# A change to a kernel

A Trainium2 kernel in raw Bass. Each change is traced through the code before it is run; then its result is given, and at the end why.

## The inputs

From the reference program:

~~~python
D_MODEL = 1024
BATCH = 1
SEQ = 256
DEPTH = 1
HEAD_DIM = 64
N_HEADS_MOBA = 8
N_HEADS_SB = 8
MOBA_WIDTH = N_HEADS_MOBA * HEAD_DIM
SB_WIDTH = N_HEADS_SB * HEAD_DIM
N_BRANCHES = 2
IN_WIDTH = 3 * MOBA_WIDTH + 3 * SB_WIDTH + N_BRANCHES * D_MODEL
MOBA_BLOCK = 256
MOBA_TOPK = 3
MOBA_Q_CHUNK = 16
SB_Q_BLOCK = 128
D_FF = 2816
CONV_WIDTH = 3
REL_BUCKETS = 32
REL_MAX_DIST = 128
NORM_EPS = 1e-6
NEG_INF = -1e30
DEPTH_2 = 2
GRID_W = 64
CTX_LEN = 256
EPS = 1e-6
A_WIDTH = D_MODEL // 2
A_CONV_W = 31
B_GROUPS = 4
B_WIDTH = D_MODEL // 2
B_GROUP_DIM = B_WIDTH // B_GROUPS
C_WIDTH = D_MODEL // 2
C_CONV_W = 3
N_Q_HEADS = (D_MODEL // 2) // HEAD_DIM
N_KV_HEADS = max(N_Q_HEADS // 4, 1)
Q_GROUP = N_Q_HEADS // N_KV_HEADS
ATT_WIDTH = N_Q_HEADS * HEAD_DIM
KV_WIDTH = N_KV_HEADS * HEAD_DIM
WINDOW = 128
BLOCK = 128
ROPE_BASE = 10000.0
NEG_INF_2 = -1e30
EVEN_IN = 3 * A_WIDTH + 2 * B_WIDTH
EVEN_MIX = A_WIDTH + B_WIDTH
ODD_MIX = C_WIDTH + ATT_WIDTH
def setup_inputs(seed=0):
    out = dict(first_inputs(seed))
    for name, value in second_inputs(seed + 1).items():
        if name != "x":
            out[name + "_2"] = value
    return out
def setup_inputs(seed=0):
    import zlib
    import numpy as np
    out = dict(_drawn_inputs(seed))
    spreads = {}
    factors = {'b_conv': 4.628,
     'ctx_2': 16.248,
     'c_ctx_2': 7.575,
     'e_norm_2': 8.0,
     'e_b_mod_2': 5.238,
     'e_a_conv_b_2': 8.0,
     'e_a_ln_g_2': 8.0,
     'e_a_ln_b_2': 8.0,
     'e_a_pw_b_2': 8.0,
     'o_norm_2': 7.673,
     'o_b_mod_2': 3.637,
     'o_sink_2': 8.0,
     'final_norm_2': 8.43}
    for name, (base, spread) in spreads.items():
        noise = np.random.default_rng([zlib.crc32(name.encode()), seed]).standard_normal(out[name].shape)
        drawn = base * np.exp(spread * noise) if base else spread * noise
        out[name] = __import__('jax').numpy.asarray(drawn.astype(out[name].dtype))
    for name, factor in factors.items():
        out[name] = (out[name] * factor).astype(out[name].dtype)
    return out
~~~

## The kernel

This version passes the check below. Parts that the changes do not touch are left out, as marked.

~~~python
import numpy as np
from contextlib import ExitStack
import concourse.bass as bass
from concourse import mybir
F32 = mybir.dt.float32
F32R = mybir.dt.float32r
BF16 = mybir.dt.bfloat16
ALU = mybir.AluOpType
ACT = mybir.ActivationFunctionType
AX_X = mybir.AxisListType.X
P = 128
T = 256
D = 1024
KT = D // P
HD = 64
NH = 8
FF_STEPS = 11
CHUNK = 2048
RAW = 4
SPL = 3
# ... lines 21 to 24 left out
LIN_QKV, LIN_GATE, LIN_BR, LIN_OUT, LIN_FFN = 0, 12, 20, 24, 28
LIN_EIN = LIN_FFN + 3 * FF_STEPS
LIN_PW = LIN_EIN + 10
LIN_EOUT = LIN_PW + 1
LIN_OIN = LIN_EOUT + 4
LIN_OOUT = LIN_OIN + 13
# ... lines 31 to 34 left out
AS_LOADED = 3
N_MOD = 48
LIN_OPEN = 1
LAST_PARTS = ((0, 3), (3, 6), (6, 8))
ADA_SC_M, ADA_SH_M, ADA_GT_M, ADA_SH_F, ADA_SC_F, ADA_GT_F = 0, 1, 8, 12, 16, 20
E_SC, E_SH, E_GT, O_SC, O_SH, O_GT = 24, 28, 32, 36, 40, 44
CONV_W = 31
HALF_TAPS = 16
# ... lines 43 to 49 stand in the diff
    return "lo_done", j + 1 - AS_LOADED - sum(i < j for i in BY_DMA)
def ffn_up(c):
    return LIN_FFN + (0 if c == 0 else 3 * c - 1 if c < FF_STEPS - 1 else 28)
def ffn_down(c):
    return LIN_FFN + (4 + 3 * c if c < FF_STEPS - 3 else 22 + c)
def stream_order():
    order = [("mod", m) for m in range(MOD_FIRST)]
    m = MOD_FIRST
    for j in range(AS_LOADED, LIN_BR + 3):
        order += [("lin", j)]
        n = int(j > AS_LOADED) + int(j == LIN_GATE - 1) if j < LIN_GATE else 0 if j == LIN_GATE else 2 if j in (LIN_GATE + 2, LIN_GATE + 4) else int(j <= LIN_BR + 1)
# ... lines 61 to 66 left out
    for j in range(LIN_FFN + 1, LIN_EIN):
# ... lines 68 to 70 left out
    for j in range(LIN_EIN, N_LIN):
        n = 2 if j == LIN_EOUT + 4 else int(j in (LIN_EIN + 2, LIN_EIN + 3) or LIN_EOUT < j < LIN_EOUT + 4 or LIN_OIN + 7 <= j < LIN_OIN + 11)
# ... lines 73 to 100 left out
def build(nc, xs_d, cond_d, vec_d, rel_d, w_d, fw_d, c0_d, c1_d, c2_d, c3_d, diff_d, out_d):
    ctx = ExitStack()
    with ctx:
# ... lines 104 to 106 left out
        def sem(name):
            if name not in sems:
                sems[name] = ctx.enter_context(nc.semaphore(name))
            return sems[name]
        raw = sb("raw", [P, RAW, CHUNK])
        w_hi = sb("w_hi", [P, SPL, CHUNK], F32R)
        w_lo = sb("w_lo", [P, SPL, CHUNK], F32R)
# ... lines 114 to 127 left out
        cond = sb("cond", [P, 2, D])
        arena = sb("arena", [P, 10496])
# ... lines 130 to 134 left out
        proj = arena[:, 0:6144].rearrange("p (c n) -> p c n", n=512)
        gate = arena[:, 6144:10240]
        cond_ada = gate[:, 3072:4096]
        cond_row, ones_row = arena[0:1, 0:D], arena[0:1, D:D + P]
        onehot = gate[0:33, 2048:2432]
        urow = gate[0:8, 2432:2816]
        norm_tmp = att[:, 0:2048].rearrange("p (k n) -> p k n", n=T)
        gain_sq = arena[:, 4096:6144].rearrange("p (k n) -> p k n", n=T)
        rstd2 = arena[:, 6144:6400]
# ... lines 144 to 146 left out
        def w_first(j):
            at = (4096, 6144, 2048)[j]
            return arena[:, at:at + CHUNK]
# ... lines 150 to 162 left out
        mix = arena[:, 0:2048]
        mix2 = arena[:, 2048:3072]
        cv = arena[:, 3072:3584].rearrange("p (t n) -> p t n", n=T)
        cg = arena[:, 3584:4096].rearrange("p (t n) -> p t n", n=T)
        gain_rows = arena[:, 6400:7424].rearrange("p (k n) -> p k n", n=P)
        last_x = gain_sq
# ... lines 169 to 177 left out
        u_pad = arena[:, 0:4 * 4 * UW].rearrange("p (t s b n) -> p t s b n", t=4, s=2, b=2)
        UDATA = (8, 7)
        b_val = arena[:, 2304:4352].rearrange("p (t n) -> p t n", n=512)
        sgate = arena[:, 4352:8448].rearrange("p (t n) -> p t n", n=512)
        conv = arena[:, 8448:10496].rearrange("p (t n) -> p t n", n=512)
        ln_tmp = arena[:, 0:2048].rearrange("p (t n) -> p t n", n=512)
        glu = arena[:, 4352:5376].rearrange("p (t n) -> p t n", n=512)
# ... lines 185 to 189 left out
        q_raw = arena[:, 0:1024]
# ... lines 191 to 228 left out
        class Steps:
            def __init__(self, eng, name):
                self.eng, self.sem, self.base = eng, sem(name), 0
            def mark(self, ins):
                self.base += 1
                ins.then_inc(self.sem, 1)
            def value(self):
                return self.base
            def wait(self):
                self.eng.wait_ge(self.sem, self.value())
# ... lines 239 to 254 left out
        def _(sp):
            def load(r, slot, freed=None):
# ... lines 257 to 263 left out
                sp.dma_start(raw[:, slot, :], src).then_inc(sem(f"arrived{slot}"), 16)
# ... lines 265 to 289 left out
        def _(pool):
# ... lines 291 to 297 left out
            for n, j in enumerate(BY_DMA):
                pool.wait_ge(sem("negated"), n + 1)
                if n:
                    pool.wait_ge(sem("lo_added"), 16 * n)
                pool.dma_start(w_lo[:, j % SPL, :].bitcast(F32), raw[:, RAW_OF_LIN[j] % RAW, :],
                               accum_op=ALU.add).then_inc(sem("lo_added"), 16)
        @block.scalar
        def _(act):
            me = Steps(act, "act_steps")
            act.dma_start(cond_row, bass.AP(cond_d.tensor, 0, [[0, 1], [1, D]])).then_inc(sem("cond_loaded"), 16)
            act.dma_start(cond[0:1, :, :], bass.AP(cond_d.tensor, D, [[0, 1], [D, 2], [1, D]])).then_inc(sem("cond_rows"), 16)
            def split(j, slot=None, rslot=None, arrived=None):
                if isinstance(j, int):
                    if j >= N_LIN:
                        return
                    r = RAW_OF_LIN[j]
                    slot, rslot, arrived = j % SPL, r % RAW, 16 * (r // RAW + 1)
                act.wait_ge(sem(f"arrived{rslot}"), arrived)
                if not isinstance(j, int) or j >= SPL + AS_LOADED:
                    act.wait_ge(sem("lin_done"), LIN_OPEN + j - (SPL - 1))
                nc.scalar.copy(w_hi[:, slot, :], raw[:, rslot, :]).then_inc(sem("hi_done"), 1)
                if j in BY_DMA:
                    nc.scalar.activation(w_lo[:, slot, :], raw[:, rslot, :], ACT.Copy, scale=-1.0).then_inc(sem("negated"), 1)
# ... lines 321 to 327 left out
            def square(name, k):
                s = NORMS[name][1]
                nc.scalar.activation(square_tmp(name)[:, k, :], xs[:, s, k, :],
                                     ACT.Square).then_inc(sem(f"sq_{name}"), 1)
            def rstd_of(name):
# ... lines 333 to 336 left out
                me.wait()
# ... lines 338 to 358 left out
            act.dma_start(bass.AP(diff_d.tensor, 3072, [[0, 1], [D, 2], [1, D]]), cond[0:1, :, :]).then_inc(sem("cond_stored"), 16)
# ... lines 360 to 426 left out
            def softplus(p):
# ... lines 428 to 431 left out
                me.wait()
                me.mark(nc.scalar.activation(soft, soft, ACT.Exp, scale=-1.0))
                me.wait()
# ... lines 435 to 443 left out
            for h in range(NH):
                j, p = LIN_GATE + h, h // 2
                if h == 0:
                    act.dma_start(cond[:, :, :], bass.AP(diff_d.tensor, 3072, [[0, P], [D, 2], [1, D]])).then_inc(sem("cond_ready"), 16)
# ... lines 448 to 552 left out
            me.wait()
# ... lines 554 to 565 left out
            for i in range(10):
                split(LIN_EIN + i + 2)
                if i == 0:
                    act.wait_ge(sem("final_sum"), 1)
                    me.mark(nc.scalar.activation(rstd_x, bank[2][:, 0:T], ACT.Ln, bias=EPS_AP, scale=1.0 / D))
                    me.wait()
# ... lines 572 to 578 left out
                act.wait_ge(sem("lin_done"), LIN_OPEN + LIN_EIN + i + 1)
# ... lines 580 to 604 left out
            me.mark(nc.scalar.activation(rstd[:, :], bank[3][:, :], ACT.Ln, bias=EPS_AP, scale=1.0 / 512))
            me.wait()
# ... lines 607 to 609 left out
            for t in range(5):
                if t < 4:
                    act.wait_ge(sem("ln_scaled"), t + 1)
                    me.mark(nc.scalar.activation(conv[:, t, :], conv[:, t, :], ACT.Silu, bias=col("ln_b", t),
# ... lines 614 to 629 left out
            def odd_square(s, k):
                act.wait_ge(sem("eout_evac"), eout_evacuated(k, s))
                square("odd_ctx" if s else "odd_x", k)
# ... lines 633 to 637 left out
            rstd_of("odd_x")
            shift_hi("odd_x")
            split(LIN_OIN + 2)
# ... lines 641 to 644 left out
            for i in range(2):
                act.wait_ge(sem("lin_done"), LIN_OPEN + LIN_OIN + i + 1)
                nc.scalar.copy(q_raw[:, 512 * i:512 * (i + 1)], wide[:, i, :]).then_inc(sem("q_raw"), 1)
            rstd_of("odd_ctx")
            shift_hi("odd_ctx")
            act.wait_ge(sem("k_done"), 1)
            nc.scalar.copy(k_raw, wide[:, 2, 0:T]).then_inc(sem("q_raw"), 1)
            split(LIN_OIN + 3)
            act.wait_ge(sem("k_done"), 2)
            nc.scalar.copy(k_all[:, T:2 * T], bank[3][:, 0:T]).then_inc(sem("kv_evac"), 1)
            split(LIN_OIN + 4)
            act.wait_ge(sem("lin_done"), LIN_OPEN + LIN_OIN + 3)
# ... lines 657 to 663 left out
            def oin_evac(c):
                act.wait_ge(sem("lin_done"), LIN_OPEN + LIN_OIN + 3 + c + 1)
# ... lines 666 to 677 left out
            split(LIN_OIN + 3 + 2)
            oin_evac(0)
            for p in range(W_PAIRS):
                split(LIN_OIN + 4 + p + 2)
# ... lines 682 to 715 left out
            rstd_of("last")
        @block.vector
        def _(dve):
            me = Steps(dve, "dve_steps")
            def mod(m, rslot, arrived, j, slot, both=None, part=None):
                if both is None:
                    both = E_SC <= m < O_GT
                    vecs = ((0, cond_ada),) if m < E_SC else ((0, cond[:, 0, :]), (1, cond[:, 1, :]))[:1 + both]
# ... lines 724 to 730 stand in the diff
                for v, c in vecs:
                    if part == 1 - v:
                        continue
                    if v:
                        if part is None:
# ... lines 736 to 743 stand in the diff
                else:
                    last.then_inc(sem("mod_done"), 1)
            def mods_before(j):
                r, mods = RAW_OF_LIN[j] - 1, []
                while r >= HEAD and ORDER[r][0] == "mod":
                    mods.insert(0, ORDER[r][1])
                    r -= 1
                return mods
            def mod_static(m, j, part=None):
                r = RAW_OF_MOD[m]
                mod(m, r % RAW, 16 * (r // RAW + 1), j, j % SPL, part=part)
            def split(j, slot=None, rslot=None, mod_before=None, done=0):
                if isinstance(j, int):
# ... lines 757 to 768 stand in the diff
                nc.vector.tensor_tensor(w_lo[:, slot, :], raw[:, rslot, :], w_hi[:, slot, :].bitcast(F32),
                                        ALU.subtract).then_inc(sem("lo_done"), 1)
            def coefficients(at, gain, scale_cols):
                nc.vector.scalar_tensor_tensor(coef[:, at:at + 8], scale_cols, 1.0, vec[:, VEC[gain]:VEC[gain] + 8],
                                               ALU.add, ALU.mult).then_inc(sem("coef_ready"), 1)
            batches = []
            def mod_bias(m0, m1):
                one = m0 < E_SC or m0 >= O_GT
# ... lines 777 to 781 left out
                nc.vector.tensor_tensor(dst, dst, bias, ALU.add).then_inc(sem("mod_biased"), 1)
                batches.append(m1)
                dve.wait_ge(sem("mod_biased"), len(batches))
            def norm(name, coefs_before, rstd_of=None, ks=range(KT), between=None):
# ... lines 786 to 790 left out
                for i in range(len(ks) + 2):
                    if i == len(ks) and between:
                        between()
                    if i < len(ks):
                        k = ks[i]
                        nc.vector.scalar_tensor_tensor(norm_tmp[:, k, :], xs[:, s, k, :],
                                                       coef[:, at + k:at + k + 1], rstd_of,
                                                       ALU.mult, ALU.mult).then_inc(sem("normed"), 1)
                    if i >= 2:
                        k = ks[i - 2]
                        dve.wait_ge(sem("norm_hi"), TILE_AT[name, k])
                        nc.vector.scalar_tensor_tensor(h_lo[:, k, s * T:(s + 1) * T], norm_tmp[:, k, :],
                                                       shift_col(sh, k, v),
                                                       h_hi[:, k, s * T:(s + 1) * T].bitcast(F32),
                                                       ALU.add, ALU.subtract).then_inc(sem("norm_lo"), 1)
# ... lines 806 to 812 left out
            def first_scaled(p0, p1, done, count):
# ... lines 814 to 818 left out
                nc.vector.scalar_tensor_tensor(out, scale, 1.0, gain, ALU.add, ALU.mult).then_inc(sem(done), 1)
                dve.wait_ge(sem(done), count)
                dve.wait_ge(sem("rstd_ready"), 1)
                for k in range(2 * p0, 2 * p1):
                    nc.vector.scalar_tensor_tensor(norm_tmp[:, k, :], xs[:, 0, k, :], coef[:, k:k + 1], rstd[:, 0:T],
                                                   ALU.mult, ALU.mult).then_inc(sem("normed"), 1)
            def first_lo(p0, p1):
                for k in range(2 * p0, 2 * p1):
                    dve.wait_ge(sem("norm_hi"), k + 1)
                    nc.vector.scalar_tensor_tensor(h_lo[:, k, 0:T], norm_tmp[:, k, :], shift_col(ADA_SH_M, k),
                                                   h_hi[:, k, 0:T].bitcast(F32), ALU.add,
# ... lines 830 to 843 left out
            split(AS_LOADED)
            first_lo(3, 4)
            for j in range(AS_LOADED - 1, LIN_GATE):
                split(j + 2)
            def negative_max(p):
                dve.wait_ge(sem(f"toeplitz_loaded{p % 2}"), 16 * (p // 2 + 1))
                dve.wait_ge(sem("scores_done"), p + 1)
                for b in range(2):
                    for n, block in enumerate(BLOCKS):
                        c = 2 * n + b
                        nc.vector.tensor_tensor_reduce(prob[:, b, block], scores[:, b, block],
                                                       toeplitz[:, p % 2, b, P * (1 - n):T], -1.0, BIG, ALU.add, ALU.min,
                                                       small[:, c:c + 1]).then_inc(sem("neg_max"), 1)
            def normalise(p):
                dve.wait_ge(sem("exp_done"), 4 * p + 4)
                me.mark(nc.vector.reciprocal(small[:, 8:12], small[:, 4:8]))
                me.wait()
# ... lines 861 to 873 left out
            for h in range(NH):
# ... lines 875 to 877 left out
                if h % 2 == 0:
# ... lines 879 to 882 left out
                    split(j + 2, done=1)
                else:
# ... lines 885 to 889 left out
                    nc.vector.scalar_tensor_tensor(soft, exponents(p), 0.0, soft, ALU.max, ALU.add).then_inc(sem("soft_ready"), 1)
                    split(j + 2, done=1)
# ... lines 892 to 898 left out
            for i in range(4):
# ... lines 900 to 905 left out
                if not two:
                    nc.vector.tensor_tensor(m, src, g, ALU.mult).then_inc(sem("br_evac"), 1)
                    split(LIN_BR + i + (2 if n == 0 else 3), done=0 if n else len(mods_before(LIN_BR + 2)))
                else:
# ... lines 910 to 913 left out
                    nc.vector.tensor_tensor(m, m, mix2, ALU.add).then_inc(sem("mixed"), 1)
                    if n:
                        dve.wait_ge(sem("sq_even_ctx"), KT)
                        nc.vector.tensor_tensor(gain_sq[:, 0:4, :], gain_sq[:, 0:4, :], gain_sq[:, 4:8, :],
                                                ALU.add).then_inc(sem("even_ctx_added"), 1)
# ... lines 919 to 926 left out
            for i in range(4):
# ... lines 928 to 930 left out
                elif i == 3:
                    dve.wait_ge(sem("sq_ffn"), 6)
                    for a in (2, 0):
                        me.mark(nc.vector.tensor_tensor(norm_tmp[:, a:a + 2, :], norm_tmp[:, a:a + 2, :],
                                                        norm_tmp[:, a + 2:a + 4, :], ALU.add))
                        me.wait()
                    nc.vector.tensor_tensor(norm_tmp[:, 0, :], norm_tmp[:, 0, :], norm_tmp[:, 1, :],
                                            ALU.add).then_inc(sem("ffn_added"), 1)
# ... lines 939 to 942 left out
                for t in range(2):
# ... lines 944 to 949 left out
                    nc.vector.scalar_tensor_tensor(xs[:, 0, k, :], src, shift_col(ADA_GT_M, k),
                                                   xs[:, 0, k, :], ALU.mult, ALU.add).then_inc(sem("out_evac"), 1)
# ... lines 952 to 957 left out
            def conv_taps(which, dst, c, src=None):
# ... lines 959 to 964 left out
                me.wait()
                for t in range(2):
                    tile = 2 * c + t + (22 if which else 0)
                    ins = nc.vector.scalar_tensor_tensor(dst[:, t, 2:T], src[:, t * T:(t + 1) * T - 2],
# ... lines 969 to 990 left out
            nc.vector.tensor_scalar(gain_col, gain_col, EPS, None, ALU.add).then_inc(sem("gain_col"), 1)
# ... lines 992 to 1014 left out
            for k in range(KT):
                if k % 2 == 0:
                    if k < 6:
                        dve.wait_ge(sem("down_bank"), k // 2 + 1)
                    else:
                        dve.wait_ge(sem("lin_done"), LIN_OPEN + LIN_EIN)
                nc.vector.scalar_tensor_tensor(xs[:, 0, k, :], wide[:, k // 2, (k % 2) * T:(k % 2 + 1) * T],
                                               shift_col(ADA_GT_F, k), xs[:, 0, k, :], ALU.mult,
                                               ALU.add).then_inc(sem("ffn_down_evac"), 1)
# ... lines 1024 to 1026 left out
                elif k == 5:
                    dve.wait_ge(sem("sq_even_x"), 3)
                    me.wait()
                    me.mark(nc.vector.scalar_tensor_tensor(norm_tmp[:, 0, :], gain_sq[:, 1, :], gain_col[:, 1:2],
                                                           norm_tmp[:, 0, :], ALU.mult, ALU.add))
                    me.wait()
                    nc.vector.scalar_tensor_tensor(norm_tmp[:, 0, :], gain_sq[:, 2, :], gain_col[:, 2:3],
                                                   norm_tmp[:, 0, :], ALU.mult, ALU.add).then_inc(sem("weighted"), 1)
# ... lines 1035 to 1039 left out
            for n in (4, 2, 1):
                ins = nc.vector.tensor_tensor(gain_sq[:, 0:n, :], gain_sq[:, 0:n, :], gain_sq[:, n:2 * n, :], ALU.add)
                if n > 1:
                    me.mark(ins)
                    me.wait()
            ins.then_inc(sem("final_added"), 1)
            tap_cols = vec[:, VEC["a_conv_w"]:VEC["a_conv_w"] + 120].rearrange("p (j b t) -> p b j t", b=2, t=4)
            nc.vector.tensor_tensor(tap_sum.rearrange("p (j t) -> p j t", t=4), tap_cols[:, 0], tap_cols[:, 1],
                                    ALU.add).then_inc(sem("tap_sum"), 1)
            taps = 0
            def tap(out, src, weight, acc, before=1):
                nonlocal taps
                dve.wait_ge(sem("conv_tap"), taps - before + 1)
                nc.vector.scalar_tensor_tensor(out, src, weight, acc, ALU.mult, ALU.add).then_inc(sem("conv_tap"), 1)
                taps += 1
            def taps_of_both(t0, j0, j1):
                nonlocal taps
                for j in range(j0, j1):
                    for n in range(2):
                        t, m1 = t0 + n, both_taps[n]
                        weight = tap_sum[:, 4 * j + t:4 * j + t + 1] if j < 15 else col("a_conv_w", 8 * j + t)
                        if j == 0:
                            nc.vector.tensor_scalar(m1, u_rows(t, 1, 0), weight, col("a_conv_b", t), ALU.mult,
                                                    ALU.add).then_inc(sem("conv_tap"), 1)
# ... lines 1064 to 1082 left out
            def add_row(t):
                dve.wait_ge(sem("conv_tap"), taps)
                if t > 1:
                    me.wait()
                ins = nc.vector.tensor_tensor(row_sum, row_sum if t > 1 else conv[:, 0, :], conv[:, t, :], ALU.add)
                if t < 3:
                    me.mark(ins)
                else:
                    ins.then_inc(sem("rows_summed"), 1)
            def fold_tokens(pair):
# ... lines 1093 to 1095 left out
                me.mark(nc.vector.tensor_tensor(high, low, high, ALU.subtract))
                me.wait()
                nc.vector.scalar_tensor_tensor(low, low, 2.0, high, ALU.mult, ALU.subtract).then_inc(sem("folded"), 1)
            for i in range(10):
                split(LIN_EIN + i + 2)
# ... lines 1101 to 1120 left out
            for t in range(4):
                nc.vector.scalar_tensor_tensor(conv[:, t, :], bank[3][:, :], -1.0 / 512, conv[:, t, :],
                                               ALU.mult, ALU.add).then_inc(sem("centered"), 1)
            for t in range(1, 4):
                dve.wait_ge(sem("ln_squares"), t + 1)
                if t > 1:
                    me.wait()
                ins = nc.vector.tensor_tensor(row_sum, row_sum, ln_tmp[:, t, :], ALU.add)
                if t < 3:
                    me.mark(ins)
                else:
                    ins.then_inc(sem("rows_summed"), 1)
            def fourier_gated(g):
                dve.wait_ge(sem("four_b"), g + 1)
                for s in range(2):
                    for parity in range(2):
                        out, src, gated = (by_parity(z, parity)[:, s] for z in (y_b[:, g, :], y_b_bank(g), sgate[:, 4 + g, :]))
                        c = 8 * parity + 2 * g + s
                        nc.vector.scalar_tensor_tensor(out, src, middle[:, c:c + 1], gated, ALU.add, ALU.mult
# ... lines 1140 to 1159 left out
            for pair in ((0, 1), (2,), (3,)):
                for t in pair:
# ... lines 1162 to 1165 left out
                    for parity in range(2):
                        pw = wide[:, t, T * parity:T * (parity + 1)].rearrange("p (s n) -> p s n", s=2)
                        nc.vector.scalar_tensor_tensor(by_parity(ln_tmp[:, t, :], parity), pw, col("pw_b", t),
                                                       by_parity(sgate[:, t, :], parity), ALU.add, ALU.mult
# ... lines 1170 to 1173 left out
                                            ALU.subtract).then_inc(sem("y_lo"), 1)
            for t in range(4):
                dve.wait_ge(sem("y_hi"), 5 + t)
                nc.vector.tensor_tensor(h_lo[:, t, :], y_b[:, t, :], h_hi[:, t, :].bitcast(F32),
                                        ALU.subtract).then_inc(sem("y_lo"), 1)
            mod_static(m, LIN_EOUT + 1)
            split(LIN_PW + 2, done=1)
            def eout_evac(i, t, s):
# ... lines 1182 to 1187 stand in the diff
                    final_scaled(range(4, KT))
                    dve.wait_ge(sem("final_scaled"), KT)
                    for m in mods_before(LIN_OIN):
                        mod_static(m, LIN_OIN)
                elif i < 2:
                    split(LIN_EOUT + i + 2)
                if i < 3:
                    dve.wait_ge(sem("lin_done"), LIN_OPEN + LIN_EOUT + i + 1)
# ... lines 1196 to 1213 stand in the diff
            for t in range(2):
                eout_evac(3, t, 1)
            split(LIN_OIN + 2)
            PARTNER = [i + 16 if i < 16 else i - 16 for i in range(32)]
            def partners(half):
                h = slice(512 * half, 512 * (half + 1))
                dve.wait_ge(sem("q_raw"), half + 1)
                me.mark(nc.vector.stream_shuffle(rot_tmp[:, h], q_raw[:, h], PARTNER))
            def turn_queries(half):
                me.wait()
                for n in range(2):
                    a = slice(512 * half + T * n, 512 * half + T * (n + 1))
                    me.mark(nc.vector.tensor_tensor(rot_tmp[:, a], rot_tmp[:, a], rope_sin, ALU.mult))
                    me.mark(nc.vector.tensor_tensor(q_raw[:, a], q_raw[:, a], rope_cos, ALU.mult))
# ... lines 1228 to 1231 left out
            norm("odd_ctx", 7)
            neg_sink = small[:, 8:16]
            me.mark(nc.vector.tensor_scalar(neg_sink, vec[:, VEC["sink"]:VEC["sink"] + 8], -1.0, None, ALU.mult))
            me.mark(nc.vector.memset(ccx[:, :, 0:1], 0.0))
            me.mark(nc.vector.memset(ccx[:, :, T + 1:T + 2], 0.0))
            turn_queries(1)
            split(LIN_OIN + 3)
            me.wait()
            nc.vector.tensor_tensor(q_rot.rearrange("p t n -> p (t n)"), q_raw, rot_tmp, ALU.add).then_inc(sem("roped"), 1)
            dve.wait_ge(sem("q_raw"), 3)
            dve.wait_ge(sem("roped"), 1)
            me.mark(nc.vector.stream_shuffle(rot_tmp[:, 0:T], k_raw, PARTNER))
            me.wait()
            me.mark(nc.vector.tensor_tensor(k_raw, k_raw, rope_cos, ALU.mult))
            me.mark(nc.vector.tensor_tensor(rot_tmp[:, 0:T], rot_tmp[:, 0:T], rope_sin, ALU.mult))
            me.wait()
            nc.vector.tensor_tensor(k_all[:, 0:T], k_raw, rot_tmp[:, 0:T], ALU.add).then_inc(sem("roped"), 1)
            sinks = vec[:, VEC["sink"]:VEC["sink"] + 8].rearrange("p (b t) -> p t b", b=2)
            neg_sinks = neg_sink.rearrange("p (b t) -> p t b", b=2)
            split(LIN_OIN + 4)
            split(LIN_OIN + 3 + 2)
            for p in range(W_PAIRS):
                t = p // 2
                dve.wait_ge(sem("ws_done"), p + 1)
                for b in range(2):
                    me.mark(nc.vector.reduce_max(small[:, 60 + b:61 + b], bank[b][:, :], AX_X, negate=True))
                me.wait()
                nb = small[:, 16 + 2 * p:18 + 2 * p]
                me.mark(nc.vector.scalar_tensor_tensor(nb, small[:, 60:62], QK, neg_sinks[:, t, :], ALU.mult, ALU.min))
                me.wait()
                if p:
                    dve.wait_ge(sem("wexp"), 3 * p)
                nc.vector.tensor_tensor(small[:, 38:40], nb, sinks[:, t, :], ALU.add).then_inc(sem("wneg_max"), 1)
                split(LIN_OIN + 4 + p + 2)
                if p in (0, 2):
                    c = p + 1
                    dve.wait_ge(sem("lin_done"), LIN_OPEN + LIN_OIN + 3 + c + 1)
# ... lines 1269 to 1274 left out
                me.mark(nc.vector.tensor_tensor(den, small[:, 32:34], small[:, 34:36], ALU.add))
                me.wait()
                me.mark(nc.vector.reciprocal(inv, den))
                me.wait()
# ... lines 1279 to 1281 left out
                if p == 5:
                    dve.wait_ge(sem("ccx_done"), 2)
                    for t in range(4):
                        me.mark(nc.vector.tensor_scalar(y_c[:, t, :], ccx[:, t, 0:T], col("o_conv", t), None, ALU.mult))
                    me.wait()
                    for k in (1, 2):
                        for t in range(4):
                            me.mark(nc.vector.scalar_tensor_tensor(y_c[:, t, :], ccx[:, t, k:k + T], col("o_conv", 4 * k + t),
                                                                   y_c[:, t, :], ALU.mult, ALU.add))
                        me.wait()
                if p == 6:
                    dve.wait_ge(sem("oin_evac"), 4)
                    me.mark(nc.vector.tensor_tensor(y_c, y_c, cb, ALU.mult))
            dve.wait_ge(sem("silu_gates"), 1)
            me.wait()
# ... lines 1297 to 1315 left out
            def add_squares(ks):
                for k in ks:
# ... lines 1318 to 1320 left out
                    nc.vector.tensor_tensor(norm_tmp[:, 0, :], norm_tmp[:, 0, :], norm_tmp[:, k, :],
                                            ALU.add).then_inc(sem("last_added"), 1)
            for i in range(4):
                if i < 3:
                    dve.wait_ge(sem("lin_done"), LIN_OPEN + LIN_OOUT + i + 1)
                for t in range(2):
# ... lines 1327 to 1332 left out
                    nc.vector.scalar_tensor_tensor(xs[:, 0, k, :], src, shift_col(O_GT, k),
                                                   xs[:, 0, k, :], ALU.mult, ALU.add).then_inc(sem("oout_evac"), 1)
# ... lines 1335 to 1348 left out
        def _(pe):
            mm = nc.tensor.matmul
            ident, ones = c0[:, 0:P], c0[:, P:2 * P]
            def remainder_ready(j):
                name, value = remainder_of(j)
                pe.wait_ge(sem(name), value)
# ... lines 1355 to 1358 left out
            def whl(slot, a, n):
                return w_hi[:, slot, a:a + n], w_lo[:, slot, a:a + n]
            def hhl(k, a, n):
                return h_hi[:, k, a:a + n], h_lo[:, k, a:a + n]
            def features(j, slot, outs, a, n, order=None, ready=None):
                remainder_ready(j)
                order = order or [(k, k) for k in range(KT)]
                for m in range(2):
                    for i, (k, hk) in enumerate(order):
                        if ready and m == 0:
                            ready(hk)
                        last = triple(outs[m], whl(slot, 256 * k + P * m, P), hhl(hk, a, n), i == 0, i == KT - 1)
                last.then_inc(sem("lin_done"), 1)
            def value_rows(j):
                half = j % 2
                remainder_ready(j)
                for m in range(2):
                    for k in range(4):
                        last = triple(wide[:, 2 + m, :], hhl(4 * half + k, P * m, P), whl(j % SPL, 512 * k, 512),
# ... lines 1378 to 1380 left out
                last.then_inc(sem("lin_done"), 1)
            def sum_squares(name, ks=range(KT), end=KT - 1):
                n, s = NORMS[name][:2]
                for k in ks:
                    pe.wait_ge(sem(f"sq_{name}"), k + 1)
                    last = mm(bank[2 + s][:, s * T:(s + 1) * T], ones, square_tmp(name)[:, k, :], start=(k == 0), stop=(k == end))
                    if n == 0 and k == 0:
                        last.then_inc(sem("lin_done"), LIN_OPEN)
                    if k == end:
                        last.then_inc(sem("sumsq"), 1)
            def staggered(j, first, second, ready):
                remainder_ready(j + 1)
                for k in range(KT):
                    ready(k)
                    for n, outs in ((0, first), (1, second[:1])):
                        for m, out in enumerate(outs):
                            last = triple(out, whl((j + n) % SPL, 256 * k + P * m, P), hhl(k, 0, T), k == 0 and m == 0,
                                          k == KT - 1, skip=True)
                            if k == KT - 1 and n == 0 and m == 1:
                                last.then_inc(sem("lin_done"), 1)
                for k in range(KT):
                    last = triple(second[1], whl((j + 1) % SPL, 256 * k + P, P), hhl(k, 0, T), k == 0, k == KT - 1)
# ... lines 1403 to 1416 left out
            sum_squares("mix")
# ... lines 1418 to 1440 left out
            for j in range(AS_LOADED):
                first_chunks(j, (6, 7))
            for j in range(AS_LOADED, LIN_GATE):
                if j % 6 < 4:
                    pe.wait_ge(sem("proj_evac"), j - 3 if j in (6, 7) else j - 1)
                    features(j, j % SPL, halves(bank[j % 2]), 0, T, ready=tile_ready("mix") if j == AS_LOADED else None)
# ... lines 1447 to 1510 left out
            for h in range(NH):
# ... lines 1512 to 1529 left out
                features(j, j % SPL, halves(bank[0]), 0, T)
            weighted_values(3, 0)
            stick_exponents(3)
            for i in range(4):
                j = LIN_BR + i
                remainder_ready(j)
# ... lines 1536 to 1578 left out
            def down(j, slot, c):
# ... lines 1580 to 1582 left out
                for k in range(2):
                    for m in range(KT):
                        last = triple(wide[:, m // 2, (m % 2) * T:(m % 2 + 1) * T], whl(slot, 1024 * k + P * m, P),
# ... lines 1586 to 1588 left out
            def up(c):
# ... lines 1590 to 1592 left out
                features(j, j % SPL, halves(bank[0]), 0, T)
                pe.wait_ge(sem("gate_conv"), c)
                features(j + 1, (j + 1) % SPL, halves(bank[1]), 0, T)
            for c in range(1, FF_STEPS):
                up(c)
                if c < FF_STEPS - 2:
                    down(ffn_down(c - 1), ffn_down(c - 1) % SPL, c - 1)
            for c in (FF_STEPS - 3, FF_STEPS - 2):
                down(ffn_down(c), ffn_down(c) % SPL, c)
            j = LIN_EIN - 1
            remainder_ready(j)
            pe.wait_ge(sem("g_lo_done"), FF_STEPS)
            for m in range(KT):
                for k in range(2):
                    last = triple(wide[:, m // 2, (m % 2) * T:(m % 2 + 1) * T], whl(j % SPL, 1024 * k + P * m, P),
# ... lines 1608 to 1610 left out
                for k in {6: (3,), 7: range(4, KT)}.get(m, ()):
                    if k == 6:
                        pe.wait_ge(sem("weighted"), 1)
                        mm(bank[3][:, 0:T], ones, norm_tmp[:, 0, :], start=False, stop=False)
                    pe.wait_ge(sem("gain_rows"), KT)
                    pe.wait_ge(sem("sq_even_x"), k + 1)
                    last = mm(bank[3][:, 0:T], gain_rows[:, k, :], gain_sq[:, k, :], start=(k == 3), stop=(k == KT - 1))
# ... lines 1618 to 1649 left out
            def ein_part(i, k, s, n):
                for m in range(2):
                    last = triple(wide[:, 2 * (i % 2) + m, s * T:(s + 1) * T], whl((LIN_EIN + i) % SPL, 256 * k + P * m, P),
                                  hhl(k, s * T, T), n == 0 and (i, s) != (0, 0), n == KT - 1, skip=True)
                return last
            remainder_ready(LIN_EIN)
# ... lines 1656 to 1659 left out
            remainder_ready(LIN_EIN + 1)
# ... lines 1661 to 1665 left out
            mm(bank[2][:, 0:T], ones, gain_sq[:, 0, :], start=True, stop=True).then_inc(sem("final_sum"), 1)
# ... lines 1667 to 1674 left out
            for i in range(2, 10):
                j = LIN_EIN + i
# ... lines 1677 to 1682 left out
                features(j, j % SPL, (wide[:, b, :], wide[:, b + 1, :]), 0, 2 * T)
# ... lines 1684 to 1693 left out
            remainder_ready(LIN_PW)
            for tiles in ((0, 1), (2,), (3,)):
                if tiles == (2,):
                    pe.wait_ge(sem("y_b"), 8)
                for k in range(4):
                    if tiles == (0, 1):
                        pe.wait_ge(sem("u_lo"), k + 1)
                    for m in tiles:
                        last = triple(wide[:, m, :], whl(LIN_PW % SPL, 512 * k + P * m, P), hhl(k, 0, 2 * T), k == 0, k == 3)
# ... lines 1703 to 1705 left out
            for i in range(3):
# ... lines 1707 to 1710 left out
                features(j, j % SPL, (wide[:, b, :], wide[:, b + 1, :]), 0, 2 * T, order,
                         None if i else lambda hk: pe.wait_ge(sem("y_lo"), (hk + 4) % KT + 1))
            j = LIN_EOUT + 3
            remainder_ready(j)
            pe.wait_ge(sem("eout_evac"), 8)
            for s in range(2):
                for m in range(2):
                    if s:
                        pe.wait_ge(sem("eout_evac"), 13 + m)
                    for n, (k, hk) in enumerate(order):
                        last = triple(wide[:, 2 + m, s * T:(s + 1) * T], whl(j % SPL, 256 * k + P * m, P),
# ... lines 1722 to 1731 stand in the diff
            sum_squares("odd_ctx", (6, 7))
            j = LIN_OIN + 2
            remainder_ready(j)
            pe.wait_ge(sem("eout_evac"), 16)
            def keys_values(s, m):
                out = wide[:, 3, s * T:(s + 1) * T] if m else bank[3][:, 0:T] if s else wide[:, 2, 0:T]
                for k in range(KT):
                    if s and m == 0:
                        tile_ready("odd_ctx")(k)
                    last = triple(out, whl(j % SPL, 256 * k + P * m, P), hhl(k, s * T, T),
# ... lines 1742 to 1755 left out
            def odd_part(c, m):
                j = LIN_OIN + 3 + c
                if m == 0:
                    remainder_ready(j)
# ... lines 1760 to 1765 left out
                for k in range(KT):
                    last = triple(wide[:, c % 2, m * T:(m + 1) * T], whl(j % SPL, 256 * k + P * m, P), hhl(k, 0, T),
# ... lines 1768 to 1822 left out
            def oout_half(i, half, m, first):
                j = LIN_OOUT + i
                for k in range(4 * half, 4 * half + 4):
                    if i == 0 and m == 0 and k >= 4 and k % 2 == 0:
                        pe.wait_ge(sem("yo_lo"), k // 2)
                    last = triple(halves(bank[i % 2])[m], whl(j % SPL, 256 * k + P * m, P), hhl(k, T, T),
# ... lines 1829 to 1831 left out
            for i in range(2):
                remainder_ready(LIN_OOUT + i)
# ... lines 1834 to 1840 left out
            features(LIN_OOUT + 2, (LIN_OOUT + 2) % SPL, halves(bank[0]), T, T)
            j = LIN_OOUT + 3
            pe.wait_ge(sem("oout_evac"), 4)
            remainder_ready(j)
            for m in range(2):
                if m:
                    pe.wait_ge(sem("oout_evac"), 6)
                for k in range(KT):
                    last = triple(bank[1 - m][:, 0:T], whl(j % SPL, 256 * k + P * m, P), hhl(k, T, T), k == 0, k == KT - 1)
                last.then_inc(sem("lin_done" if m else "oout_half"), 1)
            pe.wait_ge(sem("last_added"), 5)
            sum_squares("last", (0, 6, 7))
# ... lines 1853 to 1901 left out
def tiles(v):
# ... lines 1903 to 1975 left out
~~~

## The check

Each version is built for the chip and then run in the instruction-level simulator with its race detector on. The run must end, and the outputs must be finite and agree with the reference within bounds. A version can fail by a data race, a semaphore race, a deadlock, NaN or inf, wrong values, a read of memory that it has not written, or a refusal by the build. The simulator fills memory that was never written with NaN and refuses most reads of bytes that still belong to an earlier tile. The race detector takes semaphore waits and drains, with what follows from them, as order. Queue order serves between TensorE's matmuls and transposes, except in the row-tile case below; on another engine it does not order a compute instruction's write after an earlier compute instruction's read, whatever the distance. It also counts as data races, when nothing orders them, two engines on one PSUM bank and 32-partition quadrant, reads included; two matmuls from different row tiles of one tiling mode into one bank and quadrant; and two Pool instructions in which different Q7 cores both read or both write the same 16 partitions, the cores being counted from each operand's start partition. A wait on an engine's compute instruction covers its earlier compute instructions. Most reads of SBUF or PSUM bytes last written under another tensor's name are refused, padding included.

## Change 1, to the kernel above

~~~diff
--- before.py
+++ after.py
@@ -43,7 +43,8 @@
 CONV_STEPS = {2: [("both", 0, 0, 12)], 3: [("both", 0, 12, 16), ("parts", 0, 0, 8)], 4: [("parts", 0, 8, 16), ("parts", 1, 0, 4)],
               5: [("parts", 1, 4, 16)], 6: [("both", 2, 0, 13)], 7: [("both", 2, 13, 16), ("parts", 2, 0, 9)],
               8: [("parts", 2, 9, 16), ("parts", 3, 0, 5)], 9: [("parts", 3, 5, 16)]}
-BY_DMA = tuple(range(LIN_EIN + 4, LIN_EIN + 12))
+BY_DMA = tuple(range(LIN_EIN + 4, LIN_OIN + 1))
+MODS_APART = range(39, 44)
 def remainder_of(j):
     if j in BY_DMA:
         return "lo_added", 16 * (BY_DMA.index(j) + 1)
@@ -724,7 +725,9 @@
                 else:
                     vecs = ((0, cond[:, 0, :]), (1, cond[:, 1, :])) if both else ((0, cond_ada),)
                 dve.wait_ge(sem(f"arrived{rslot}"), arrived)
-                if not isinstance(j, int) or j >= SPL + AS_LOADED:
+                apart = m in MODS_APART
+                products = arena[:, 8448:8448 + D] if apart else None
+                if not apart and j >= SPL + AS_LOADED:
                     dve.wait_ge(sem("lin_done"), LIN_OPEN + j - (SPL - 1))
                 if not isinstance(m, int) or m:
                     dve.wait_ge(sem("mod_done"), m)
@@ -736,8 +739,12 @@
                             me.mark(last)
                         me.wait()
                     for t in range(2):
+                        if apart and (t or v):
+                            if t:
+                                me.mark(last)
+                            me.wait()
                         last = nc.vector.scalar_tensor_tensor(
-                            w_lo[:, slot, D * t:D * (t + 1)], raw[:, rslot, D * t:D * (t + 1)], 1.0, c, ALU.mult, ALU.mult,
+                            products if apart else w_lo[:, slot, D * t:D * (t + 1)], raw[:, rslot, D * t:D * (t + 1)], 1.0, c, ALU.mult, ALU.mult,
                             accum_out=modv[:, bass.ds(4 * m + 2 * t + v, 1)])
                 if part == 0:
                     me.mark(last)
@@ -757,12 +764,12 @@
                     if j >= N_LIN:
                         return
                     slot, rslot = j % SPL, RAW_OF_LIN[j] % RAW
-                    if j in BY_DMA:
-                        return
                 if isinstance(j, int):
                     for mod_before in mods_before(j)[done:]:
                         mod_static(mod_before, j)
                     mod_before = (mods_before(j) or [None])[-1]
+                    if j in BY_DMA:
+                        return
                 if mod_before is not None:
                     dve.wait_ge(sem("mod_done"), mod_before + 1)
                 dve.wait_ge(sem("hi_done"), j + 1 - AS_LOADED)
@@ -1182,6 +1189,10 @@
                 c, k = eout_k(i, t, s)
                 nc.vector.scalar_tensor_tensor(xs[:, s, k, :], wide[:, 2 * (i % 2) + t, c], shift_col(E_GT, k, s),
                                                xs[:, s, k, :], ALU.mult, ALU.add).then_inc(sem("eout_evac"), 1)
+            def add_squares_of(name, k):
+                tiles = gain_sq if name == "odd_ctx" else norm_tmp
+                dve.wait_ge(sem(f"sq_{name}"), k + 2)
+                nc.vector.tensor_tensor(tiles[:, k, :], tiles[:, k, :], tiles[:, k + 1, :], ALU.add).then_inc(sem("odd_added"), 1)
             dve.wait_ge(sem("final_scaled"), 4)
             for i in range(4):
                 if i == 2:
@@ -1196,18 +1207,18 @@
                     for t in range(2):
                         for s in range(2):
                             eout_evac(i, t, s)
+                if i in (1, 2):
+                    add_squares_of("odd_x", 2 * i - 2)
                 if i == 2:
-                    split(LIN_OIN, done=2)
                     mod_bias(36, 44)
                     coefficients(32, "o_norm", mod_row(O_SC, 0))
                     coefficients(40, "o_norm", mod_row(O_SC, 1))
+                    add_squares_of("odd_x", 4)
             for t in range(2):
                 dve.wait_ge(sem("eout_x"), t + 1)
                 eout_evac(3, t, 0)
             for k in (0, 2, 4):
-                dve.wait_ge(sem("sq_odd_ctx"), k + 2)
-                nc.vector.tensor_tensor(gain_sq[:, k, :], gain_sq[:, k, :], gain_sq[:, k + 1, :],
-                                        ALU.add).then_inc(sem("odd_ctx_added"), 1)
+                add_squares_of("odd_ctx", k)
             split(LIN_OIN + 1)
             norm("odd_x", 7)
             dve.wait_ge(sem("lin_done"), LIN_OPEN + LIN_EOUT + 4)
@@ -1722,10 +1733,11 @@
                                       hhl(hk, s * T, T), n == 0, n == KT - 1)
                     last.then_inc(sem("eout_x" if s == 0 else "lin_done" if m else "eout_ctx"), 1)
                     if s == 0 and m == 0:
-                        sum_squares("odd_x", range(6))
+                        pe.wait_ge(sem("odd_added"), 3)
+                        sum_squares("odd_x", (0, 2, 4))
                     if s == 1 and m == 0:
                         sum_squares("odd_x", (6, 7))
-                        pe.wait_ge(sem("odd_ctx_added"), 3)
+                        pe.wait_ge(sem("odd_added"), 6)
                         sum_squares("odd_ctx", (0, 2, 4))
             pe.wait_ge(sem("eout_evac"), 12)
             staggered(LIN_OIN, halves(wide[:, 0, :]), halves(wide[:, 1, :]), tile_ready("odd_x"))
~~~

### Trace

1. Hunks in order.
 - Constants: `BY_DMA` runs to `LIN_OIN + 1`, and `MODS_APART = range(39, 44)` is new. This touches `negated`, `lo_added`, `lo_done`.
 - `mod`: apart mods write `arena[:, 8448:9472]` instead of `w_lo` and drop the `lin_done` wait.
 - `mod`: extra marks and waits between the products of an apart mod (`dve_steps`).
 - DVE `split`: runs the mods first, then returns for `BY_DMA`.
 - `add_squares_of`: adds `norm_tmp` (odd_x) or `gain_sq` (odd_ctx) tiles and increments `odd_added`.
 - eout loop: odd_x adds after i=1 and i=2, `split(LIN_OIN, done=2)` removed, ctx adds moved into the helper.
 - PE: waits `odd_added` 3 and 6 and sums odd_x tiles 0, 2, 4.

2. Numbers. LIN_EIN = 28 + 33 = 61, LIN_PW = 71, LIN_EOUT = 72, LIN_OIN = 76. Old `BY_DMA` is 65..72 (8 chunks), new is 65..76 (12 chunks). `remainder_of(73)` is (`lo_added`, 144), of 75 is 176, of 76 is 192. `remainder_of(77)` is (`lo_done`, 77+1-3-12 = 63). DVE increments `lo_done` for 3..64 (62 times), then for 77 as number 63. The counts agree.

3. Mods. The counts in `stream_order` give one mod each at 73, 74, 75 and two at 76, and 83..86 take the last four (44..47). So 39..43 belong to 73..76, matching `MODS_APART`. Could a mod still write a `w_lo` slot that ACT now negates into? Only 73..76 are newly negated, and their mods are all apart. That closes.

4. Products inside one mod. v=0,t=0 writes; at t=1 `me.mark(last)` and `me.wait()` come first. For v=1 the printed `me.mark(last)` and `me.wait()` precede t=0, and the added wait there is idle. At t=1 there is another mark and wait. The last instruction gets `mod_done`. Each instruction is marked once, and the next mod starts with `dve.wait_ge(sem("mod_done"), m)`. The overlapping writes are ordered.

5. Does 8448:9472 still hold live data? It is `conv[:, 0:2, :]`. Mod 39 is issued after the DVE `y_lo` loop. PE waits `u_lo` up to 4 before the pw product ends, and the DVE evacuation of that product sits behind it; its exact wait is left out. The DVE reads of `conv` should then be ordered before the new write by that chain rather than by queue order. Whether another name lies there is in left-out lines; nothing printed shows it.

6. ACT and Pool for 73..76. ACT `split(76)` waits `lin_done >= 1 + 76 - 2 = 75`, so chunk 73, the old user of slot 1, is done. It writes `w_hi`, then `-raw` into `w_lo` rounded to F32R, and increments `negated` to 12. Pool waits `negated` 12 and `lo_added` 176, then issues the accumulating DMA into `w_lo[:, 1, :]`. All 16 arrive only at `lo_added` 192. Under the Trainium skill's DMA page, the data is known to have landed only when the full count has arrived, and an accumulate reads its destination and writes it later. Every reader of slot 1 therefore needs `lo_added` 192.

7. Readers of the new remainders on PE.
 - 73 and 74 are the i=1 and i=2 trips of `for i in range(3)`, using `features(j, ...)`, which begins with `remainder_ready(j)`: 144 and 160.
 - 75 has a printed `remainder_ready(j)`: 176.
 - 76 is read by `staggered(LIN_OIN, ...)`. That function begins with `remainder_ready(j + 1)`, so it waits `lo_done >= 63` for chunk 77 only. Its first trip reads `whl((j + n) % SPL, ...)` with n=0, which is slot 1 of `w_lo`, holding chunk 76.

8. Was one wait enough earlier? Yes: 76 and 77 were both `lo_done`, increments 66 and 67 from DVE in order, so waiting for 77 covered 76. Now 76 counts on `lo_added`, and 77 stays on `lo_done`.

9. Can another chain supply 192?
 - `lo_done` 63: DVE `split(77)` waits `hi_done` 75. ACT made that after its own negation of 76 but without waiting for Pool's DMA.
 - Arrival of 77: the raw order is 72, m39, 73, m40, 74, m41, 75, m42, m43, 76, 77. With RAW = 4, chunk 77 takes the buffer of 75, so its load implies at most `lo_added` 176. Buffer reuse that needs 76 starts with chunk 80.
 - `tile_ready("odd_x")` follows the norm, which depends on squares, rstd and coefficients. ACT's `rstd_of("odd_x")` and `shift_hi("odd_x")` come before `split(LIN_OIN + 2)`, and none of the printed lines takes `lo_added`.
 - `pe.wait_ge(sem("eout_evac"), 12)` concerns `wide`, and the hunk's `odd_added` waits concern squares.
 The whole body of `staggered` that touches slot 1 is printed, and it holds no other remainder wait. So PE's read of `w_lo` slot 1 and the DMA's read-modify-write of it are unordered.

10. The squares. Add 0 of odd_x waits `sq_odd_x` 2, add 2 waits 4, add 4 waits 6. The adds give `odd_added` 1..3, and the ctx adds give 4..6, all from DVE. PE waits 3 before summing 0, 2, 4 and 6 before ctx. The odd tiles 1, 3, 5 are reused by `norm("odd_x", 7)`, which consumes the rstd that ACT forms from the sum that PE makes after `odd_added` 3, so the DVE reads are ordered. That `square_tmp("odd_x")` is `norm_tmp` is left out, though odd_ctx is in `gain_sq`.

11. Deadlock? PE at chunk 75, s=0, m=0 now needs `odd_added` 3. That needs DVE's evacuations through i=2 and mods 42 and 43. Mod 42's load waits on mod 40, and mod 43's load on `lo_added` for 74. Neither needs chunk 75 done on PE. The earlier code already needed `sq_odd_x` 6 at this point. No cycle appears in the printed lines.

12. Weighing. The mod scratch, the counts and the squares hold as far as printed. The fault that does not depend on timing is chunk 76: its remainder moved to `lo_added`, while `staggered` waits only for 77's `lo_done`. Nothing orders the two, so the detector should report the PE read of `w_lo[:, 1, :]` against Pool's accumulating DMA even if the DMA finishes early. Wrong values would be a consequence and would come second. The forecast is a data race.

Verdict before the run: it fails with a data race (chance of passing: 5 in 100).

### Result

The version failed with a data race.

~~~text
RaceCondition: Single-core race (core 0)
READ(w_lo) without proper synchronization with prior op WRITE(w_lo) that updates lo_added to 192, but this READ only waited on lo_added >= 176. The prior op is SDMA packets on SWDGE queue 0 (qPoolDynamic) engines 0,1,2,3,4,5,6,7,8,9,10,11,12,13,14,15 (#11 on engine 0).
Prior Instruction I-383 :  PL DMACopy wait:S[lo_added]>=176 out=[dt.float32@w_lo_set+2048:[[6144, 128], [1, 2048]]] in=[dt.float32@raw_set+2048:[[8192, 128], [1, 2048]]] queue=qPoolDynamic mode=Copy oob_is_err=True cce_op=AluOpType.add single_packet=False ant_dge_precooked=False  update:S[lo_added]+=16
Current Instruction I-7390 :  PE Matmult out=[dt.float32@psum_set+2048:[[4096, 128], [1, 256]]] in=[dt.float32r@h_hi_set:[[4096, 128], [1, 256]], dt.float32r@w_lo_set+2048:[[6144, 128], [1, 128]]] start_tensor_calc=False stop_tensor_calc=False tile_size=(128, 128) tile_position=(0, 0) 
~~~

## Trying a fix

Steps 7 to 9 found this. I-7390 is PE's read of `w_lo` slot 1, chunk 76, with `lo_added` known only to 176; I-383 is Pool's add raising it to 192. A repair can wait for 192 before `staggered(LIN_OIN, ...)`; its call site leaves other callers unchanged.

~~~diff
--- before.py
+++ after.py
@@ -1741,4 +1741,5 @@
                         sum_squares("odd_ctx", (0, 2, 4))
             pe.wait_ge(sem("eout_evac"), 12)
+            remainder_ready(LIN_OIN)
             staggered(LIN_OIN, halves(wide[:, 0, :]), halves(wide[:, 1, :]), tile_ready("odd_x"))
             sum_squares("odd_ctx", (6, 7))
~~~

`remainder_ready(LIN_OIN)` waits `lo_added` 16 * 12 = 192, the full count of the last accumulating DMA, and every read in `staggered` follows it. That DMA needs `negated` 12, whose ACT split needs `lin_done` 75, met after chunk 73, so no cycle appears. Chunk 77 keeps `lo_done` 63. The remaining risk is the reuse of `arena[:, 8448:9472]` or of a raw buffer, whose waits are partly left out. A pass is likely. Chance of passing: 85 in 100.

The patched version passed the check.

The pass confirms that `remainder_ready(LIN_OIN)` before the call supplied the missing wait; the patched version was not run on a chip. It cures the fault and keeps every part of the change. PE gives up starting chunk 76's products before its accumulate has landed. The same wait inside `staggered`, beside `remainder_ready(j + 1)`, would be another place. The new scratch and sums had no run of their own.

## Why change 1 failed

The deciding rule is in the Trainium skill's DMA page: only the full increment means that all data has landed, and an accumulate reads its destination and writes it later. In the original kernel both chunks had DVE remainders, `lo_done` 66 and 67, so the wait for 77 covered 76. A chip has no other order here either. A read before the DMA's write finds the negated raw chunk as ACT rounded it, so its products would be wrong (not run on a chip).

The trace in hindsight. The forecast of a data race was right, by the true cause. Steps 7 and 8 decided it and hold, and step 9 closed the other chains. Step 5 is false where it says that nothing printed shows another name on `arena[:, 8448:9472]`: `gate` is `arena[:, 6144:10240]`, so it and its parts `onehot`, `urow` and `cond_ada` reach those columns. This does no harm, because `conv` had already taken the columns over and mods 39 to 43 multiply by `cond`, not by `cond_ada`. Step 5 also rested on the left-out wait of the pw evacuation, and step 10 on the left-out `square_tmp`. The patched version keeps the scratch at 8448, the `odd_added` sums and the changed waits, so its pass settles those doubts, and step 11's about a deadlock, for the simulator.

To carry over. When a chunk's producer moves from one semaphore to another, look for every consumer that waits only for a later chunk. Here that wait covered the moved chunk because both were counted in order on the same semaphore. After the move, the consumer needs an order after the new producer, here the new semaphore's count, by its own wait or through another chain of waits or drains.
